# A change to a kernel

A Trainium2 kernel in raw Bass. Each change is traced through the code before it is run; then its result is given, and at the end why.

## The inputs

From the reference program:

~~~python
D_MODEL = 1024
BATCH = 1
SEQ = 256
DEPTH = 2
MIX_A = 512
SGU_GROUPS = 4
SGU_DG = MIX_A // SGU_GROUPS
CHUNK = 128
N_Q_HEADS = 8
N_KV_HEADS = 2
HEAD_DIM = 64
GQ = N_Q_HEADS // N_KV_HEADS
MIX_B = N_Q_HEADS * HEAD_DIM
MIX_WIDTH = MIX_A + MIX_B
WINDOW = 128
BLOCK = 128
N_BUCKETS = 32
MAX_DISTANCE = 128
D_FF = 2816
IN_COLS = 2 * MIX_A + MIX_B + 2 * N_KV_HEADS * HEAD_DIM
EPS = 1e-6
NEG_INF = -1e30
kernel_name = "hybrid_sgu_swa_macaron_encoder"
_drawn_inputs = setup_inputs
def setup_inputs(seed: int = 0) -> dict:
    key = jax.random.key(seed)
    ks = jax.random.split(key, 20)
    f = jnp.float32
    nrm = lambda k, shape, scale: jax.random.normal(k, shape, f) * scale
    gain = lambda k, shape: 1.0 + 0.05 * jax.random.normal(k, shape, f)
    return {
        "x": jax.random.normal(ks[0], (BATCH, SEQ, D_MODEL), f),
        "ffn1_norm": gain(ks[1], (DEPTH, D_MODEL)),
        "ffn1_w_in": nrm(ks[2], (DEPTH, D_MODEL, 2 * D_FF), D_MODEL ** -0.5),
        "ffn1_w_out": nrm(ks[3], (DEPTH, D_FF, D_MODEL), D_FF ** -0.5),
        "mix_norm": gain(ks[4], (DEPTH, D_MODEL)),
        "w_mix_in": nrm(ks[5], (DEPTH, D_MODEL, IN_COLS), D_MODEL ** -0.5),
        "sgu_norm": gain(ks[6], (DEPTH, MIX_A)),
        "sgu_w": nrm(ks[7], (DEPTH, SGU_GROUPS, CHUNK, CHUNK), 0.5 * CHUNK ** -0.5),
        "sgu_b": gain(ks[8], (DEPTH, SGU_GROUPS, CHUNK)),
        "q_norm": gain(ks[9], (DEPTH, HEAD_DIM)),
        "k_norm": gain(ks[10], (DEPTH, HEAD_DIM)),
        "sink": nrm(ks[11], (DEPTH, N_Q_HEADS), 0.5),
        "rel_bias": nrm(ks[12], (N_BUCKETS, N_Q_HEADS), 0.5),
        "w_mix_out": nrm(ks[13], (DEPTH, MIX_WIDTH, D_MODEL), MIX_WIDTH ** -0.5),
        "ffn2_norm": gain(ks[14], (DEPTH, D_MODEL)),
        "ffn2_w_in": nrm(ks[15], (DEPTH, D_MODEL, 2 * D_FF), D_MODEL ** -0.5),
        "ffn2_w_out": nrm(ks[16], (DEPTH, D_FF, D_MODEL), D_FF ** -0.5),
    }
def setup_inputs(seed=0):
    import zlib
    import numpy as np
    out = dict(_drawn_inputs(seed))
    spreads = {}
    factors = {'sgu_norm': 3.929, 'q_norm': 8.0, 'k_norm': 8.0, 'sink': 8.0}
    for name, (base, spread) in spreads.items():
        noise = np.random.default_rng([zlib.crc32(name.encode()), seed]).standard_normal(out[name].shape)
        drawn = base * np.exp(spread * noise) if base else spread * noise
        out[name] = __import__('jax').numpy.asarray(drawn.astype(out[name].dtype))
    for name, factor in factors.items():
        out[name] = (out[name] * factor).astype(out[name].dtype)
    return out
~~~

## The kernel

This version passes the check below. Parts that the changes do not touch are left out, as marked.

~~~python
from contextlib import ExitStack
import numpy as np
import concourse.bass as bass
from concourse import mybir
F32 = mybir.dt.float32
F32R = mybir.dt.float32r
BF16 = mybir.dt.bfloat16
ACT = mybir.ActivationFunctionType
ALU = mybir.AluOpType
AX_X = mybir.AxisListType.X
P = 128
EPS = 1e-6
NEG_INF = -1e30
WINDOW = 128
N_BUCKETS = 32
MAX_DISTANCE = 128
SLOTS = 5
RAW = 5
UNIT = 2048
FC = 256
OUT_TILES = (4, 6, 0, 2)
# ... lines 22 to 28 stand in the diff
    return {3: 3, 4: 3, 7: 7, 8: 7}.get(c)
def stage_made(s):
    def inner(c):
# ... lines 32 to 41 stand in the diff
        made.remove((s, "out", 0))
        made.insert(made.index((s, "in", 2, 0)) + 1, (s, "out", 0))
    return made
def whole(stage):
    out = []
    for L in range(LAYERS):
        out += stage(2 * L) + [(2 * L, "mix", n) for n in MIX] + stage(2 * L + 1)
    return out
MADE, USED = whole(stage_made), whole(stage_used)
NTH_MADE = {u: i for i, u in enumerate(MADE)}
NTH_USED = {u: i for i, u in enumerate(USED)}
def loads_of(u):
    if u[1] != "sum":
        return [u]
    return [(u[0], "sum", u[2], n) for n in {"B11": ("B11",), "T1": ("B12",), "T2": ("B22",), "B21": ("B21",)}.get(u[3], ())]
LAST_READ = {"B11": "T4", "B12": "T3", "B21": "T4", "B22": "B22"}
def freed_by(load):
    return load if load[1] != "sum" else (load[0], "sum", load[2], LAST_READ[load[3]])
def places():
    slot, before, count = {}, {}, {}
    holds = [None] * RAW
    turns = [0] * RAW
    for load in [x for u in MADE for x in loads_of(u)]:
        r = min(range(RAW), key=lambda i: (-1 if holds[i] is None else NTH_MADE[freed_by(holds[i])], i))
        before[load], slot[load] = holds[r], r
        holds[r] = load
        turns[r] += 1
        count[load] = turns[r]
    return slot, before, count
RAW_SLOT, RAW_BEFORE, RAW_COUNT = places()
RAW_OF = {"B11": "B11", "B21": "B21", "B22": "B22", "T1": "B11", "T2": "B11", "T4": "B11", "T3": "B12"}
HT_SLOT = {0: 0, 1: 1, 2: 0, 5: 1, 3: 0, 4: 1, 6: 0, 9: 1, 7: 0, 8: 1, 10: 0}
# ... lines 74 to 88 left out
SILU_ORDER = counts(lambda s: both((0, 1, 2, 5, 3, 6, 9, 7, 10)))
H_ORDER = SILU_ORDER
HT_ORDER = H_ORDER
# ... lines 92 to 95 left out
ADD_ORDER = counts(lambda s: [(c, n) for c in QUADS for n in ("T1", "T2", "T3", "T4")])
SNAP_ORDER = counts(lambda s: [(c, n) for c in QUADS for n in ("s1", "s2", "s3")])
# ... lines 98 to 122 left out
FILLS = ["k0", "k1", "q0", "q1", "p0a", "p0b", "p1a", "p1b", "p2a", "p2b", "p3a", "p3b"]
# ... lines 124 to 129 left out
def encoder(nc, x, ffn1_norm, ffn1_w_in, ffn1_w_out, mix_norm, w_mix_in, sgu_norm, sgu_w, sgu_b,
# ... lines 131 to 154 left out
    with ExitStack() as ctx:
# ... lines 156 to 178 left out
        s1, s2, s3 = xgs[0][:, 0, :], xgs[0][:, 1, :], xgs[1][:, 0, :]
# ... lines 180 to 250 left out
        h_done = sem("h_done")
# ... lines 252 to 330 left out
        def _(sp):
# ... lines 332 to 339 left out
            def load_in(s, c, u):
                def parts(dst):
                    d = dst.rearrange("p (k g n) -> p k g n", k=4, g=2)
                    for g in range(2):
                        yield d[:, :, g, :], w_in[s % 2][s // 2, :, 4 * u:4 * u + 4, g * DFF + c * FC:g * DFF + (c + 1) * FC]
                load((s, "in", c, u), parts)
            def load_block(s, c, name):
                def parts(dst):
                    d = dst.rearrange("p (k n) -> p k n", k=4)
                    k0, col = 4 * (name[1] == "2"), DFF * (name[2] == "2") + c * FC
                    for i in range(2):
                        yield d[:, 2 * i:2 * i + 2, :], w_in[s % 2][s // 2, :, k0 + 2 * i:k0 + 2 * i + 2, col:col + 2 * FC]
                load((s, "sum", c, name), parts)
# ... lines 353 to 362 left out
            def load_out(s, c):
                def parts(dst):
                    for kk in range(2):
                        yield dst[:, kk * D:(kk + 1) * D], w_out[s % 2][s // 2, :, 2 * c + kk, :]
                load((s, "out", c), parts)
# ... lines 368 to 390 left out
            def store_h(s, c):
                sp.wait_ge(h_turned, TRIP_ORDER[s, c])
                sp.dma_start(h_rows, h_turns).then_inc(h_stored, 16)
            def load_h(s, c):
                sp.wait_ge(h_stored, 16 * TRIP_ORDER[s, c])
                for g in range(4):
                    src = bass.AP(h_rows.tensor, g * P, [[2 * FC, 32], [32 * 2 * FC, 4], [1, P]])
                    sp.dma_start(h_cols[32 * g:32 * g + 32, :].rearrange("p (i n) -> p i n", i=4), src
                                 ).then_inc(h_loaded, 16)
            def store_g(s, c):
                sp.wait_ge(g_turned, TRIP_B_ORDER[s, c])
                sp.dma_start(g_rows, g_turns).then_inc(g_stored, 16)
# ... lines 403 to 413 left out
                    sp.wait_ge(x_stored[half], 16 * (n + 1))
                    for g in range(4):
                        src = bass.AP(x_rows.tensor, half * P * 512 + g * P, [[512, 32], [32 * 512, 4], [1, P]])
                        sp.dma_start(xgs[1][32 * g:32 * g + 32, half, :].rearrange("p (i n) -> p i n", i=4), src
                                     ).then_inc(x_back[half], 16)
            def ffn_weights(s, after):
                def inner(c):
                    load_in(s, c, 0)
                    load_in(s, c, 1)
                inner(1)
                load_out(s, 0)
                if s > 0:
                    load_in(s, 2, 0)
                    trip_of_x(s - 1)
                    load_in(s, 2, 1)
                else:
                    inner(2)
                load_block(s, 3, "B11")
                load_out(s, 1)
                if by_trip(s, 0):
                    store_h(s, 0)
                load_block(s, 3, "B12")
                if by_trip(s, 0):
                    load_h(s, 0)
                load_in(s, 5, 0)
                store_h(s, 1)
                load_block(s, 3, "B22")
                load_h(s, 1)
                load_out(s, 2)
                store_h(s, 2)
                load_in(s, 5, 1)
# ... lines 445 to 478 stand in the diff
                if after is not None:
                    after()
            sp.dma_start(xs[:, 0, :], x_tiles[0]).then_inc(x_loaded[0], 16)
            load_first(0, 0)
            load_first(0, 1, (0,))
            sp.dma_start(xs[:, 1, :], x_tiles[1]).then_inc(x_loaded[1], 16)
            load_first(0, 1, (1,))
            for L in range(DEPTH):
                ffn_weights(2 * L, lambda: load_mix(L, "KV", 3 * MIX_A, 4 * HD, 0))
                for name, col in (("Q", 2 * MIX_A), ("V", MIX_A), ("U", 0)):
                    for u in range(2):
                        load_mix(L, f"{name}{u}", col, MIX_A, 4 * u)
                for i in range(3):
                    load_mix_out(L, i)
                store_a(L, 0)
                load_mix_out(L, 3)
                load_a(L, 0)
                store_a(L, 1)
                load_in(2 * L + 1, 0, 0)
                load_a(L, 1)
                load_in(2 * L + 1, 0, 1)
                ffn_weights(2 * L + 1, (lambda: load_first(L + 1, 0)) if L < DEPTH - 1 else None)
                if L < DEPTH - 1:
                    load_first(L + 1, 1)
            for t, half in ((0, 0), (0, 1), (1, 0)):
                sp.wait_ge(x_new, n_x_new(DEPTH - 1, 2, t, half))
                cols = slice(half * 512, (half + 1) * 512)
                sp.dma_start(out_tiles[t][:, cols], xs[:, t, cols]).then_inc(stored, 16)
            sp.wait_ge(x_new, n_x_new(DEPTH - 1, 2, 1, 1))
            sp.dma_start(out_tiles[1][:, 512:768], xs[:, 1, 512:768]).then_inc(stored, 16)
            sp.wait_ge(stored, 80)
        @block.gpsimd
        def _(pool):
# ... lines 512 to 528 left out
                rsqrt(L, inv[:, t:t + 1], ms[:, t:t + 1], mean[:, 30 + t:31 + t], D, 1).then_inc(inv_done, 1)
            def norm(L, name, c0, groups, n):
                pool.wait_ge(sums_done, n_of(L, NORMED, name))
                rsqrt(L, rstd[:, c0:c0 + groups], sums[:, c0:c0 + groups], mean[:, c0:c0 + groups], n,
                      groups).then_inc(rstd_done, 1)
            inverse_rms(0, 0, 0)
            with nc.allow_non_contiguous_dma(reason="256 numbers, once"):
                pool.dma_start(rb[:, :], rel_bias.rearrange("b h -> h b")).then_inc(rb_loaded, 16)
            for r0, v in ((16, mix_norm), (32, ffn2_norm)):
                pool.dma_start(rows[r0:r0 + 2 * KT, :], v.rearrange("l (k p) -> (l k) p", p=P)).then_inc(rows_loaded, 16)
            for r0, v in ((48, q_norm), (50, k_norm)):
                pool.dma_start(rows[r0:r0 + 2, :].rearrange("l (a d) -> l a d", a=2),
                               v.unsqueeze(1).to_broadcast([DEPTH, 2, HD])).then_inc(head_rows_loaded, 16)
            pool.dma_start(rows[52:60, :], sgu_b.rearrange("l g p -> (l g) p")).then_inc(head_rows_loaded, 16)
            step(pool.memset(brow, NEG_INF))
            inverse_rms(0, 0, 1)
            pool.wait_ge(rb_loaded, 16)
            zero = WINDOW + P - 1
            for a, z, b in runs_of_buckets():
                last = pool.tensor_copy(brow[:, zero + a:zero + z], rb[:, b:b + 1].to_broadcast([NH, z - a]))
            step(last)
            pool.wait_ge(units_used, n_used((0, "out", 1)))
            pool.dma_start(bias_rows, brow.unsqueeze(1).to_broadcast([NH, COPIES, RELS])).then_inc(bias_stored, 16)
            for L in range(DEPTH):
                s = 2 * L
                if L == 0:
                    pool.wait_ge(bias_stored, 16)
                for j, u in enumerate([(s, "sum", 3, "B11"), (s, "sum", 3, "T2"), (s, "in", 5, 0), (s, "in", 6, 0)]):
                    pool.wait_ge(units_used, n_used(u))
                    pool.dma_start(ws[32 * j:32 * j + 32, :, :].rearrange("a g (i b) -> a (g i) b", b=32),
                                   sgu_w[L].rearrange("g (i a) q -> a (g i) q", a=32)[:, :, 32 * j:32 * j + 32]
                                   ).then_inc(mix_params, 16)
# ... lines 561 to 567 stand in the diff
                inverse_rms(L, 1, 0)
                inverse_rms(L, 1, 1)
                for t in range(2):
                    norm(L, f"K{t}", 2 * t, 2, HD)
                for t in range(2):
                    norm(L, f"Q{t}", 4 + 8 * t, NH, HD)
                for t in range(2):
                    norm(L, f"V{t}", 20 + 4 * t, NG, P)
                inverse_rms(L, 2, 0)
                inverse_rms(L, 2, 1)
                if L < DEPTH - 1:
                    inverse_rms(L, 3, 0)
                    inverse_rms(L, 3, 1)
        @block.scalar
        def _(act):
            def hi_of(u, cols=slice(0, UNIT)):
                if slot_before(u) is not None:
                    act.wait_ge(units_used, slot_before(u))
                return act.activation(w_hi[:, slot_of(u), cols], raw[:, raw_of(u), cols], ACT.Copy)
            def split(u):
                r, n = landed(u)
                act.wait_ge(unit_loaded[r], n)
                hi_of(u).then_inc(hi_ready, 1)
            def split_term(s, c, name):
                u = (s, "sum", c, name)
                if name[0] == "B":
                    split(u)
                    return
                act.wait_ge(terms_added, ADD_ORDER[s, c, name])
                hi_of(u).then_inc(hi_ready, 1)
            def split_first(L, p):
                u = (2 * L, "in", 0, p)
                act.wait_ge(first_loaded[p], 32 * (L + 1))
                hi_of(u, slice(0, UNIT // 2)).then_inc(half_hi, 1)
            def split_rest(L, p):
                u = (2 * L, "in", 0, p)
                r, n = landed(u)
                act.wait_ge(unit_loaded[r], n)
                act.activation(w_hi[:, slot_of(u), UNIT // 2:], raw[:, raw_of(u), UNIT // 2:], ACT.Copy).then_inc(hi_ready, 1)
            def silu(s, c, t):
                if t == 0:
                    act.wait_ge(gu_ready, GU_ORDER[s, c])
                else:
                    act.wait_ge(units_used, n_used((s, "in", c, 1)))
                if c == 0:
# ... lines 613 to 618 stand in the diff
                    act.wait_ge(sums_added, SUM_ORDER[s, c, "gate0"])
                    act.activation(s1, s1, ACT.Silu, scale=inv[:, 0:1]).then_inc(silu_done, 1)
                else:
                    act.wait_ge(units_used, n_used((s, "sum", c, "T4")))
                    act.wait_ge(h_done, H_ORDER[s, c + 2, 1])
                    act.activation(gate_pair, QUAD_BANKS[c][0][:, :], ACT.Silu, scale=inv[:, 1:2]).then_inc(silu_done, 1)
            def copy_sum(s, c, name):
                to, after = {"s1": (s1, "B11"), "s2": (s2, "T2"), "s3": (s3, "T3")}[name]
                act.wait_ge(units_used, n_used((s, "sum", c, after)))
                act.activation(to, QUAD_BANKS[c][0][:, :], ACT.Copy).then_inc(sums_copied, 1)
            def x_hi(s):
                for j, x_ in enumerate((x5, x7, x6, x3)):
                    act.wait_ge(x_combined, 4 * s + j + 1)
                    act.activation(xc[:, 0, j, :], x_, ACT.Copy).then_inc(xc_hi_done, 1)
            def take_hT(s, c, t):
                act.wait_ge(hT_psum, HT_PSUM_ORDER[s, c, t])
                if c == 10:
                    act.wait_ge(units_used, n_used((s, "out", 7)))
                act.activation(hT_hi[:, 0, :, t * P:(t + 1) * P],
                               HT[c][t][:, 0:FC].rearrange("p (k n) -> p k n", k=2), ACT.Copy).then_inc(hT_hi_done, 1)
            def round_h(s, c):
                act.wait_ge(h_loaded, 64 * TRIP_ORDER[s, c])
                if c in HT_BEFORE:
                    act.wait_ge(units_used, n_used((s, "out", HT_BEFORE[c])))
                for kk in range(2):
                    act.activation(h_as_tokens(hT_hi[:, HT_SLOT[c], kk, :]), h_as_loaded(h_cols, kk), ACT.Copy
                                   ).then_inc(hT_hi_done, 1)
            def round_pair(s, c, t):
                if t == 0:
                    act.wait_ge(units_used, n_used((s, "out", HT_BEFORE[c])))
                    act.wait_ge(g_loaded, 64 * TRIP_B_ORDER[s, c])
                else:
# ... lines 651 to 672 left out
            def ffn(L, f, after):
                s = 2 * L + f
                def made(c, u):
                    split((s, "in", c, u))
                def out(c):
                    split((s, "out", c))
                def term(c, name):
                    split_term(s, c, name)
                made(1, 0)
                if s == 0:
                    silu(s, 0, 0)
                    sum_squares(0, -1, 1)
                    silu(s, 0, 1)
                    made(1, 1)
                    out(0)
                else:
# ... lines 689 to 692 left out
                    made(1, 1)
                    silu(s, 0, 0)
                    take_xT_back(L, 2 * f)
                    out(0)
                    silu(s, 0, 1)
                if not by_trip(s, 0):
                    take_hT(s, 0, 0)
                    take_hT(s, 0, 1)
                made(2, 0)
                silu(s, 1, 0)
                silu(s, 1, 1)
                if by_trip(s, 0):
                    round_h(s, 0)
                made(2, 1)
                term(3, "B11")
                round_h(s, 1)
                out(1)
                x_hi(s)
                term(3, "T1")
                silu(s, 2, 0)
                made(5, 0)
                silu(s, 2, 1)
                term(3, "T2")
                copy_sum(s, 3, "s1")
                out(2)
                round_h(s, 2)
                term(3, "T3")
                made(5, 1)
                term(3, "B22")
                copy_sum(s, 3, "s2")
                term(3, "B21")
                copy_sum(s, 3, "s3")
# ... lines 725 to 769 stand in the diff
                elif L < DEPTH - 1:
                    split_first(L + 1, 0)
                    split_rest(L + 1, 0)
                silu(s, 10, 1)
                take_hT(s, 10, 0)
                if after is not None:
                    split(after[1])
                elif L < DEPTH - 1:
                    split_first(L + 1, 1)
                    split_rest(L + 1, 1)
                take_hT(s, 10, 1)
                if after is None and L == DEPTH - 1:
                    act.wait_ge(x_new, n_x_new(L, 2, 1, 1) + 1)
                    act.dma_start(out_tiles[1][:, 768:1024], xs[:, 1, 768:1024]).then_inc(stored, 16)
                    return
                sum_squares(L, 2 * f, 0)
                if after is None:
                    if L < DEPTH - 1:
                        take_xT(L, 3, 0)
                else:
                    take_xT(L, 1, 0)
                    split(after[2])
                if after is not None:
                    sum_squares(L, 2 * f, 1)
            def take(L, name, dst, func, width):
                t = int(name[-1])
                if t == 0:
                    act.wait_ge(proj_ready, n_of(L, PROJ, name[:-1]))
                else:
                    last = {"KV": "KV", "Q": "Q1", "V": "V1", "U": "U1"}[name[:-1]]
                    act.wait_ge(units_used, n_used((2 * L, "mix", last)))
                if name[:-1] == "KV":
# ... lines 802 to 896 left out
        def _(dve):
# ... lines 898 to 916 left out
            def add_term(s, c, name):
                to, other = {"T1": ("B11", "B12"), "T2": ("B11", "B22"), "T3": ("B12", "B22"), "T4": ("B11", "B21")}[name]
                r, n = landed((s, "sum", c, other))
                dve.wait_ge(unit_loaded[r], n)
                if name == "T3":
                    r, n = landed((s, "sum", c, to))
                    dve.wait_ge(unit_loaded[r], n)
                a, b = [raw[:, RAW_SLOT[s, "sum", c, x_], :] for x_ in (to, other)]
                dve.tensor_tensor(a, a, b, ALU.add).then_inc(terms_added, 1)
            def multiply(s, c, t):
                dve.wait_ge(silu_done, SILU_ORDER[s, c, t])
                up, silu_ = BANKS[c][t][:, FC:2 * FC], gate[:, t, :]
                if not by_trip(s, c):
                    dve.scalar_tensor_tensor(out=h[:, t, :], in0=up, scalar=0.5, in1=silu_, op0=ALU.mult, op1=ALU.mult
                                             ).then_inc(h_done, 1)
                    return
                for kk in range(2):
                    to = h_blocks.rearrange("p (g t k n) -> p t k g n", g=4, t=2, k=2)[:, t, kk, :, :]
                    last = dve.scalar_tensor_tensor(out=to, in0=up[:, kk * P:(kk + 1) * P].rearrange("p (g n) -> p g n", g=4),
                                                    scalar=0.5,
                                                    in1=silu_[:, kk * P:(kk + 1) * P].rearrange("p (g n) -> p g n", g=4),
                                                    op0=ALU.mult, op1=ALU.mult)
                last.then_inc(h_done, 1)
            def add_gate(s, c):
                dve.wait_ge(sums_copied, SNAP_ORDER[s, c, "s1"])
                dve.wait_ge(units_used, n_used((s, "sum", c, "B21")))
                dve.tensor_tensor(s1, s1, QUAD_BANKS[c][1][:, :], ALU.add).then_inc(sums_added, 1)
            def add_up(s, c, t):
                to, name, after = (s2, "s2", "B22") if t == 0 else (s3, "s3", "T3")
# ... lines 946 to 948 left out
            def multiply_pair(s, c, t):
# ... lines 950 to 955 left out
                up, silu_ = (s2, s1) if t == 0 else (s3, gate_pair)
# ... lines 957 to 962 left out
                last.then_inc(h_done, 1)
            def turn_h(s, c):
                dve.wait_ge(h_done, H_ORDER[s, c, 1])
                dve.transpose(h_turns, h_blocks).then_inc(h_turned, 1)
            def turn_g(s, c):
                dve.wait_ge(h_done, H_ORDER[s, c, 0])
# ... lines 969 to 1070 left out
            def ffn(L, f, after):
                s = 2 * L + f
                def made(c, u):
                    split((s, "in", c, u))
                def out(c):
                    split((s, "out", c))
                def term(c, name):
                    split((s, "sum", c, name))
                made(1, 0)
                if s == 0:
                    multiply(s, 0, 0)
                    multiply(s, 0, 1)
                    made(1, 1)
                    out(0)
                else:
                    made(1, 1)
                    take_xT_back(L, 2 * f)
                    multiply(s, 0, 0)
                    out(0)
                    multiply(s, 0, 1)
# ... lines 1091 to 1095 left out
                made(2, 0)
                if s == 0:
                    dve.wait_ge(rows_T, 2)
                    step(dve.tensor_copy(gall[:, 2 * KT:NROW], C0[:, 2 * KT:NROW]))
                    dve.sem_inc(gain_taken, 1)
                else:
                    dve.wait_ge(h_turned, TRIP_ORDER[s, 0])
                multiply(s, 1, 0)
                multiply(s, 1, 1)
                if by_trip(s, 0):
                    rest_h(s, 0)
                turn_h(s, 1)
                made(2, 1)
                combine_x(s)
                term(3, "B11")
                add_term(s, 3, "T1")
                rest_h(s, 1)
                out(1)
                rest_x(s)
                multiply(s, 2, 0)
                term(3, "T1")
                add_term(s, 3, "T2")
                multiply(s, 2, 1)
                turn_h(s, 2)
                made(5, 0)
                term(3, "T2")
                add_term(s, 3, "T3")
                out(2)
                rest_h(s, 2)
                term(3, "T3")
                add_term(s, 3, "T4")
                made(5, 1)
                term(3, "B22")
                term(3, "B21")
                add_up(s, 3, 1)
# ... lines 1131 to 1164 stand in the diff
                term(7, "B21")
                add_up(s, 7, 1)
# ... lines 1167 to 1173 stand in the diff
                made(10, 1)
# ... lines 1175 to 1190 stand in the diff
                elif L < DEPTH - 1:
                    split_first(L + 1, 0)
                    split_rest(L + 1, 0)
                multiply(s, 10, 1)
                take_hT(s, 10, 0)
                if after is not None:
                    split(after[1])
                elif L < DEPTH - 1:
                    split_first(L + 1, 1)
                    split_rest(L + 1, 1)
                take_hT(s, 10, 1)
                residual(L, 2 * f, 0)
                if after is None:
                    if L < DEPTH - 1:
                        take_xT(L, 3, 0)
                else:
                    take_xT(L, 1, 0)
                residual(L, 2 * f, 1)
                if after is not None:
                    split(after[2])
            def sum_of(L, name, c0, groups, n):
                dve.wait_ge(sq_done, n_of(L, NORMED, name))
                dve.tensor_reduce(sums[:, c0:c0 + groups], sq[:, 0:groups * n].rearrange("p (g n) -> p g n", g=groups),
                                  AX_X, ALU.add).then_inc(sums_done, 1)
            def scale_k(L, t):
                dve.wait_ge(rstd_done, n_of(L, NORMED, f"K{t}"))
                for g in range(2):
                    last = dve.tensor_scalar(kd[:, t, g, :].rearrange("p (a d) -> p a d", a=2),
                                             kv[:, t, g * HD:(g + 1) * HD].unsqueeze(1).to_broadcast([P, 2, HD]),
                                             rstd[:, 2 * t + g:2 * t + g + 1], None, ALU.mult)
                last.then_inc(k_normed, 1)
            def scale_q(L, t):
# ... lines 1223 to 1367 left out
        def _(pe):
# ... lines 1369 to 1402 left out
            def term_product(s, c, name, bank_):
                u = (s, "sum", c, name)
                j = {"T1": 0, "T3": 1, "T2": 2, "B22": 3}.get(name)
                split_ready(u)
                for k in range(4):
                    if j is None:
                        kx, t = {"B11": (k, 0), "B21": (4 + k, 0), "T4": (4 + k, 1)}[name]
# ... lines 1410 to 1412 left out
                    opened = name not in ("B11", "B21", "T1")
# ... lines 1414 to 1480 left out
                    for kk in range(2):
                        c = slice(kk * D + 512 + 256 * q, kk * D + 768 + 256 * q)
                        h_hi, h_lo = hT_hi[:, 0, kk, P:2 * P], hT_lo[:, 0, kk, P:2 * P]
                        pe.matmul(to, h_hi, w_hi[:, slot, c], start=q == 1 and kk == 0, stop=False, skip_group_check=q == 0)
                        pe.matmul(to, h_hi, w_lo[:, slot, c], start=False, stop=False, skip_group_check=q == 0)
                        last = pe.matmul(to, h_lo, w_hi[:, slot, c], start=False, stop=kk == 1, skip_group_check=q == 0)
                    last.then_inc(quarter_sum if q == 0 else units_used, 1)
            def ffn(L, f):
                s = 2 * L + f
                def enter(c, t, u):
                    last = project((s, "in", c, u), t, u, BANKS[c][t][:, :], 2 * FC)
                    if t == 0 and u == 1:
                        last.then_inc(gu_ready, 1)
                def enter_entry(t, u):
                    pe.wait_ge(xT_lo_done, n_tran(L, 2 * f, t, u))
                    enter(0, t, u)
                def transpose_h(c, t):
                    pe.wait_ge(h_done, H_ORDER[s, c, t])
                    for kk in range(2):
                        last = pe.transpose(HT[c][t][:, kk * P:(kk + 1) * P], h[:, t, kk * P:(kk + 1) * P], ident[:, :])
                    last.then_inc(hT_psum, 1)
                def leave(c, t, last_of_all=False):
                    if quad_of(c):
                        pe.wait_ge(hT_lo_done, HT_ORDER[s, quad_of(c), t])
                    else:
                        pe.wait_ge(hT_lo_done, HT_ORDER[s, c, 1 if by_trip(s, c) else t])
                    cols, i = slice(t * P, (t + 1) * P), HT_SLOT[c]
                    last = sum_out((s, "out", c), t, lambda kk: hT_hi[:, i, kk, cols], lambda kk: hT_lo[:, i, kk, cols],
                                   c == 0, last_of_all or c == 10, t == 1)
                    if t == 0 and c == 10:
                        last.then_inc(acc_ready, 1)
# ... lines 1512 to 1536 stand in the diff
                    pe.wait_ge(xc_lo_done, 4 * s + 4)
                    term_product(s, c, "B22", d)
                    pe.wait_ge(h_done, H_ORDER[s, c + 2, 0])
                    term_product(s, c, "B21", b)
                    pe.wait_ge(sums_copied, SNAP_ORDER[s, c, "s3"])
                    term_product(s, c, "T4", a)
                    pe.wait_ge(h_done, H_ORDER[s, c + 2, 1])
# ... lines 1544 to 1552 stand in the diff
                    enter(1, 1, 0)
                    transpose_h(0, 0)
                    transpose_h(0, 1)
                    enter(1, 0, 1)
                    other_rows()
                    enter(1, 1, 1)
                    pe.wait_ge(gain_taken, 2)
                    leave(0, 0)
                    leave(0, 1)
                    for t in range(2):
                        pe.wait_ge(h_done, H_ORDER[s, 0, t])
                        enter(2, t, 0)
                else:
                    enter_entry(0, 0)
                    enter_entry(0, 1)
                    enter(1, 0, 0)
                    enter(1, 0, 1)
                    enter_entry(1, 0)
                    enter_entry(1, 1)
                    enter(1, 1, 0)
                    enter(1, 1, 1)
                    for t in range(2):
                        pe.wait_ge(h_done, H_ORDER[s, 0, t])
                        enter(2, t, 0)
                    leave(0, 0)
                    leave(0, 1)
                enter(2, 0, 1)
# ... lines 1580 to 1586 stand in the diff
                transpose_h(10, 0)
                leave(7, 1)
                transpose_h(10, 1)
                leave(8, 0)
                leave(10, 0)
                leave(8, 1, f == 1 and L == DEPTH - 1)
                pe.wait_ge(x_new, n_x_new(L, 2 * f, 0, 1))
                pe.wait_ge(hT_lo_done, HT_ORDER[s, 10, 1])
                if f == 1:
                    if L < DEPTH - 1:
                        transpose_x(L, 3, 0)
                else:
                    transpose_x(L, 1, 0)
                final = (s, "out", 10)
                split_ready(final)
                for n in range(2):
                    if n == 1 and f == 1 and L == DEPTH - 1:
                        last_columns()
                        break
                    for kk in range(2):
                        last = products([acc[1][n][:, :]], hT_hi[:, 0, kk, P:2 * P], hT_lo[:, 0, kk, P:2 * P],
                                        slot_of(final), [slice(kk * D + n * 512, kk * D + (n + 1) * 512)],
                                        False, kk == 1, f == 1 and L == DEPTH - 1)
                    last.then_inc(half_sum if n == 0 else units_used, 1)
            def fill(L, name, blocks):
                n = FILLS.index(name)
                if n >= 2:
                    before = FILLS[n - 2]
                    if before in BY_DVE:
                        pe.wait_ge(tr_dve, n_of(L, BY_DVE, before))
                    else:
                        pe.wait_ge(tr_act, n_of(L, BY_ACT, before))
# ... lines 1619 to 1635 left out
            def probs_T(L, r):
                pe.wait_ge(probs_normed, L * 4 + (r + 1))
                first = FILLS.index(f"p{r}a")
                to = [TR[(first + part) % 2] for part in range(2)]
                for before in FILLS[first - 2:first]:
# ... lines 1641 to 1778 left out
~~~

## The check

Each version is built for the chip and then run in the instruction-level simulator with its race detector on. The run must end, and the outputs must be finite and agree with the reference within bounds. A version can fail by a data race, a semaphore race, a deadlock, NaN or inf, wrong values, a read of memory that it has not written, or a refusal by the build. The simulator fills memory that was never written with NaN and refuses most reads of bytes that still belong to an earlier tile.

## Change 1, to the kernel above

~~~diff
--- before.py
+++ after.py
@@ -22,7 +22,8 @@
 QUADS = (3, 7)
 SINGLES = (0, 1, 2, 5, 6, 9, 10)
 TERMS = ("B11", "T1", "T2", "T3", "B22", "B21", "T4")
-FIRST_OUT = {3: 1, 7: 4}
+FILLERS = {3: (("out", 1), ("in", 5, 0), ("out", 2), (("in", 5, 1),)),
+           7: (("out", 3), ("out", 4), ("in", 9, 0), (("out", 6), ("in", 9, 1)))}
 MIX = ("KV", "Q0", "Q1", "V0", "V1", "U0", "U1", "M0", "M1", "M2", "M3")
 LAYERS = 2
 def quad_of(c):
@@ -32,10 +33,11 @@
         return [(s, "in", c, 0), (s, "in", c, 1)]
     def quad(c):
         term = {n: (s, "sum", c, n) for n in TERMS}
-        return [term["B11"], (s, "out", FIRST_OUT[c]), term["T1"], (s, "in", c + 2, 0), term["T2"], (s, "out", c - 1), term["T3"],
-                (s, "in", c + 2, 1), term["B22"], term["B21"], term["T4"], (s, "in", c + 3, 0), (s, "out", c + 2),
-                (s, "in", c + 3, 1), (s, "out", c)]
-    return [*inner(0), *inner(1), (s, "out", 0), *inner(2), *quad(3), *quad(7), (s, "out", 8), (s, "out", 10)]
+        first, second, third, fourth = FILLERS[c]
+        return [term["B11"], (s, *first), term["T1"], (s, *second), term["T2"], (s, *third), term["T3"], *[(s, *x) for x in fourth],
+                term["B22"], term["B21"], term["T4"]]
+    return [*inner(0), *inner(1), (s, "out", 0), *inner(2), *quad(3), *inner(6), (s, "out", 5),
+            *quad(7), *inner(10), (s, "out", 9), (s, "out", 7), (s, "out", 8), (s, "out", 10)]
 def stage_used(s):
     made = stage_made(s)
     if s > 0:
@@ -445,34 +447,34 @@
                 load_h(s, 2)
                 load_block(s, 3, "B21")
                 load_in(s, 6, 0)
+                load_in(s, 6, 1)
+                store_h(s, 5)
                 load_out(s, 5)
-                load_in(s, 6, 1)
+                load_h(s, 5)
+                load_block(s, 7, "B11")
+                store_g(s, 3)
                 load_out(s, 3)
-                store_h(s, 5)
-                load_block(s, 7, "B11")
-                load_h(s, 5)
-                load_out(s, 4)
-                store_g(s, 3)
-                load_block(s, 7, "B12")
                 store_h(s, 3)
                 load_g(s, 3)
                 load_h(s, 3)
+                load_block(s, 7, "B12")
+                load_out(s, 4)
+                store_h(s, 6)
+                load_block(s, 7, "B22")
+                load_h(s, 6)
                 load_in(s, 9, 0)
-                load_block(s, 7, "B22")
                 load_out(s, 6)
-                store_h(s, 6)
                 load_in(s, 9, 1)
-                load_h(s, 6)
                 load_block(s, 7, "B21")
                 load_in(s, 10, 0)
+                load_in(s, 10, 1)
                 load_out(s, 9)
-                load_in(s, 10, 1)
+                store_h(s, 9)
                 load_out(s, 7)
-                store_h(s, 9)
+                load_h(s, 9)
                 load_out(s, 8)
-                load_h(s, 9)
+                store_g(s, 7)
                 load_out(s, 10)
-                store_g(s, 7)
                 store_h(s, 7)
                 load_g(s, 7)
                 load_h(s, 7)
@@ -561,7 +563,7 @@
                 pool.dma_start(sgain[:, :], sgu_norm[bass.ds(L, 1), :].partition_broadcast(P)[:, 0, :]).then_inc(mix_params, 16)
                 pool.dma_start(sinks[:, :], sink[bass.ds(L, 1), :].partition_broadcast(P)[:, 0, :]).then_inc(mix_params, 16)
                 for i, u in enumerate([(s, "sum", 7, "B22"), (s, "sum", 7, "B21"), (s, "sum", 7, "T4"), (s, "in", 10, 0),
-                                       (s, "out", 9), (s, "in", 10, 1), (s, "out", 7), (s, "out", 8)]):
+                                       (s, "in", 10, 1), (s, "out", 9), (s, "out", 7), (s, "out", 8)]):
                     pool.wait_ge(units_used, n_used(u))
                     src = bass.AP(bias_rows.tensor, P - 1 - COPIES * i, [[RELS - 1, COPIES], [COPIES * RELS, NH], [1, 3 * P]])
                     pool.dma_start(bias[COPIES * i:COPIES * (i + 1), :, :], src).then_inc(bias_loaded, 16)
@@ -613,6 +615,8 @@
                     act.wait_ge(inv_done, n_inv(s // 2, 2 * (s % 2), t))
                 if c == 1:
                     act.wait_ge(h_done, H_ORDER[s, 0, t])
+                if c in (6, 10) and t == 0:
+                    act.wait_ge(h_done, H_ORDER[s, c - 3, 1])
                 act.activation(gate[:, t, :], BANKS[c][t][:, 0:FC], ACT.Silu, scale=inv[:, t:t + 1]).then_inc(silu_done, 1)
             def silu_pair(s, c, t):
                 if t == 0:
@@ -725,45 +729,45 @@
                 term(3, "T4")
                 made(6, 0)
                 silu(s, 5, 0)
-                out(5)
                 silu(s, 5, 1)
                 made(6, 1)
+                out(5)
                 silu_pair(s, 3, 0)
+                term(7, "B11")
+                silu_pair(s, 3, 1)
+                round_h(s, 5)
                 out(3)
-                silu_pair(s, 3, 1)
-                term(7, "B11")
-                round_h(s, 5)
-                out(4)
+                silu(s, 6, 0)
                 term(7, "T1")
+                silu(s, 6, 1)
                 round_pair(s, 3, 0)
                 round_pair(s, 3, 1)
-                silu(s, 6, 0)
+                out(4)
+                term(7, "T2")
                 made(9, 0)
-                silu(s, 6, 1)
-                term(7, "T2")
+                round_h(s, 6)
+                term(7, "T3")
                 copy_sum(s, 7, "s1")
                 out(6)
-                round_h(s, 6)
-                term(7, "T3")
                 made(9, 1)
+                copy_sum(s, 7, "s2")
                 term(7, "B22")
-                copy_sum(s, 7, "s2")
                 term(7, "B21")
                 copy_sum(s, 7, "s3")
                 term(7, "T4")
                 made(10, 0)
                 silu(s, 9, 0)
-                out(9)
                 silu(s, 9, 1)
                 made(10, 1)
                 silu_pair(s, 7, 0)
+                out(9)
+                silu_pair(s, 7, 1)
                 out(7)
-                silu_pair(s, 7, 1)
+                round_h(s, 9)
                 out(8)
-                round_h(s, 9)
-                out(10)
                 round_pair(s, 7, 0)
                 round_pair(s, 7, 1)
+                out(10)
                 silu(s, 10, 0)
                 if after is not None:
                     split(after[0])
@@ -1131,34 +1135,34 @@
                 term(3, "T4")
                 made(6, 0)
                 multiply(s, 5, 0)
-                out(5)
                 multiply(s, 5, 1)
                 turn_h(s, 5)
                 add_up(s, 3, 0)
                 made(6, 1)
                 add_gate(s, 3)
+                out(5)
                 multiply_pair(s, 3, 0)
                 turn_g(s, 3)
-                out(3)
+                term(7, "B11")
                 multiply_pair(s, 3, 1)
-                term(7, "B11")
                 rest_h(s, 5)
                 turn_h(s, 3)
                 add_term(s, 7, "T1")
-                out(4)
+                out(3)
                 term(7, "T1")
+                multiply(s, 6, 0)
+                multiply(s, 6, 1)
                 add_term(s, 7, "T2")
                 rest_pair(s, 3, 0)
                 rest_pair(s, 3, 1)
-                multiply(s, 6, 0)
-                made(9, 0)
-                multiply(s, 6, 1)
                 turn_h(s, 6)
+                out(4)
                 term(7, "T2")
                 add_term(s, 7, "T3")
-                out(6)
+                made(9, 0)
                 rest_h(s, 6)
                 term(7, "T3")
+                out(6)
                 add_term(s, 7, "T4")
                 made(9, 1)
                 term(7, "B22")
@@ -1167,7 +1171,6 @@
                 term(7, "T4")
                 made(10, 0)
                 multiply(s, 9, 0)
-                out(9)
                 multiply(s, 9, 1)
                 turn_h(s, 9)
                 add_up(s, 7, 0)
@@ -1175,16 +1178,17 @@
                 add_gate(s, 7)
                 multiply_pair(s, 7, 0)
                 turn_g(s, 7)
-                out(7)
+                out(9)
                 multiply_pair(s, 7, 1)
-                out(8)
                 rest_h(s, 9)
                 turn_h(s, 7)
+                out(7)
                 if f == 0:
                     layer_gains(L)
-                out(10)
+                out(8)
                 rest_pair(s, 7, 0)
                 rest_pair(s, 7, 1)
+                out(10)
                 multiply(s, 10, 0)
                 if after is not None:
                     split(after[0])
@@ -1512,25 +1516,35 @@
                 def leave_both(c):
                     leave(c, 0)
                     leave(c, 1)
+                def enter_halves(c, u):
+                    for t in range(2):
+                        pe.wait_ge(h_done, H_ORDER[s, {5: 2, 9: 6}[c], t])
+                        enter(c, t, u)
                 def quad(c):
                     a, b, d = [x_[:, :] for x_ in QUAD_BANKS[c]]
                     term_product(s, c, "B11", a)
-                    leave_both(FIRST_OUT[c])
+                    leave_both({3: 1, 7: 3}[c])
                     if c == 3:
                         pe.wait_ge(h_done, H_ORDER[s, 1, 1])
                     else:
                         pe.wait_ge(sums_added, SUM_ORDER[s, 3, "gate0"])
                     pe.wait_ge(xc_lo_done, 4 * s + 1)
                     term_product(s, c, "T1", d)
-                    for t in range(2):
-                        pe.wait_ge(h_done, H_ORDER[s, c - 1, t])
-                        enter(c + 2, t, 0)
+                    if c == 3:
+                        enter_halves(c + 2, 0)
+                    else:
+                        leave_both(4)
                     pe.wait_ge(sums_copied, SNAP_ORDER[s, c, "s1"])
                     pe.wait_ge(xc_lo_done, 4 * s + 3)
                     term_product(s, c, "T2", a)
-                    leave_both(c - 1)
+                    if c == 3:
+                        leave_both(2)
+                    else:
+                        enter_halves(c + 2, 0)
                     pe.wait_ge(sums_copied, SNAP_ORDER[s, c, "s2"])
                     term_product(s, c, "T3", a)
+                    if c == 7:
+                        leave_both(6)
                     enter(c + 2, 0, 1)
                     enter(c + 2, 1, 1)
                     pe.wait_ge(sums_added, SUM_ORDER[s, c, "up1"])
@@ -1544,9 +1558,9 @@
                     enter(c + 3, 0, 0)
                     pe.wait_ge(sums_added, SUM_ORDER[s, c, "up0"])
                     enter(c + 3, 1, 0)
-                    leave_both(c + 2)
                     enter(c + 3, 0, 1)
                     enter(c + 3, 1, 1)
+                    leave_both(c + 2)
                 if s == 0:
                     enter_first()
                     enter(1, 0, 0)
@@ -1580,7 +1594,6 @@
                 enter(2, 1, 1)
                 pe.wait_ge(h_done, H_ORDER[s, 1, 0])
                 quad(3)
-                leave_both(3)
                 pe.wait_ge(silu_done, SILU_ORDER[s, 3, 1])
                 quad(7)
                 leave(7, 0)
~~~

### Trace

1. The hunks, in order.
 - `FILLERS` replaces `FIRST_OUT`. `stage_made` is reordered, which moves MADE/USED, the `w_hi`/`w_lo` slots (5), the RAW slots (5) and, for the moved units, the `units_used` and `hi_ready` counts.
 - SP: loads of chunks 6, 7, 9, 10 and outs 3 to 10 are permuted against `store_h`, `load_h`, `store_g`. This touches `raw`, `h_rows`, `h_cols`, `h_turned`, `h_stored`, `h_loaded`.
 - Pool: `(s, "in", 10, 1)` and `(s, "out", 9)` swap in the bias list.
 - `silu`: a new wait on `h_done` for c in (6, 10), t == 0, guarding `gate`.
 - ACT ffn: splits, silus and rounds are reordered.
 - DVE ffn, two hunks: splits, `multiply`, `add_term`, `rest_pair`, `turn_h` are reordered (`raw`, `h_blocks`, `h_turns`).
 - DVE, end of stage: outs 9, 7, 8, 10 move.
 - PE `quad`: `enter_halves` is new; the leave order changes; the outer `leave_both(3)` is removed.

2. MADE against the engines. With `FILLERS[3]`, quad 3 gives B11, out1, T1, in5_0, T2, out2, T3, in5_1, B22, B21, T4, as before. Then in6_0, in6_1, out5. Quad 7 gives B11, out3, T1, out4, T2, in9_0, T3, out6, in9_1, B22, B21, T4, then in10_0, in10_1, out9, out7, out8, out10. ACT's splits come in this order: `out(5)`, `term(7, "B11")`, `out(3)`, T1, `out(4)`, T2, `made(9, 0)`, T3, `out(6)`, `made(9, 1)`. DVE's do too, and so does PE: `leave_both({3: 1, 7: 3}[c])`, T1, `leave_both(4)`, T2, `enter_halves`, T3, `leave_both(6)`. The pool list has the new order of in10_1 and out9. The orders agree.

3. SP's load order against `places()`. Loads from MADE: B11, out3, B12 (for T1), out4, B22 (for T2), in9_0, none for T3, out6, in9_1, none for B22, B21. SP issues exactly that. RAW slots follow. Number quad 3's B11 as position 0. After B21 of chunk 3 the slots free at positions {10, 10, 6, 7, 8}. in6_0 takes the slot freed at 6 (T3), in6_1 the one at 7, out5 the one at 8, B11 of chunk 7 and out3 the two freed at T4. Then B12 takes in6_0's slot, out4 takes in6_1's, B22 takes out5's. Each predecessor is split before chunk 7's T1, so the slots alone do not block.

4. The stores mixed into the loads are the next question, since SP takes its waits in program order. `store_h(s, 5)` follows in6_0 and in6_1. DVE's `turn_h(s, 5)` needs `made(6, 0)` and both `multiply(s, 5, t)`; nothing there needs a later load. Closed. `store_g(s, 3)` follows the load of B11 of chunk 7; `turn_g(s, 3)` stands after `out(5)` and `multiply_pair(s, 3, 0)`, both fed by earlier loads. Closed. `store_h(s, 3)` needs `turn_h(s, 3)`, which stands after `term(7, "B11")`, `multiply_pair(s, 3, 1)` and `rest_h(s, 5)`; the loads of B11 and `load_h(s, 5)` are earlier on SP. Closed.

5. `store_h(s, 6)`. SP's new order is:
 `load_block(s, 7, "B12")`, `load_out(s, 4)`, `store_h(s, 6)`, `load_block(s, 7, "B22")`, `load_h(s, 6)`.
 `store_h` begins with `sp.wait_ge(h_turned, TRIP_ORDER[s, c])`. Which DVE instructions stand before `turn_h(s, 6)`? The new DVE order is `turn_h(s, 3)`, `add_term(s, 7, "T1")`, `out(3)`, `term(7, "T1")`, `multiply(s, 6, 0)`, `multiply(s, 6, 1)`, `add_term(s, 7, "T2")`, `rest_pair(s, 3, 0)`, `rest_pair(s, 3, 1)`, `turn_h(s, 6)`.
 `add_term` for T2 has `to, other = ("B11", "B22")`, and so executes `r, n = landed((s, "sum", c, other))` and `dve.wait_ge(unit_loaded[r], n)` for B22 of chunk 7.

6. Can either wait be met otherwise? For stage 0, chunk 0 does not go by trip (it is transposed on PE), so the turns made before DVE blocks are chunks 1, 2, 5, 3, four of them; chunk 6 is the fifth. The definition of `TRIP_ORDER` is left out, but it is a position in the turn order and the diff does not change it. A value of 4 for chunk 6 would let `store_h(s, 6)` send chunk 3's turned rows in the version that passes. `turn_h` is the printed increment of `h_turned`, one each. On the other side, the loads that count on B22's RAW slot are out5 and then B22 itself; B22 is the latest turn there, and the next load in that slot (10's out9, by the slot rule) is behind it on SP. No earlier load raises the count to B22's.

7. Could the load be issued by another engine? `load_block` is nested in SP's function beside `store_h`; the body of `load` is left out, but it is called at that point in SP's stream. The unmodified order had `load_block(s, 7, "B22")` before `store_h(s, 6)`, so its T2 sum did not depend on the turn. In quad 3 the similar `store_h(s, 1)` precedes B22 of chunk 3, but there `turn_h(s, 1)` stands before `combine_x` and both add_terms. The cycle in quad 7 is therefore: SP waits for `turn_h(s, 6)`; DVE, in order, waits at `add_term(s, 7, "T2")` for B22; B22 is behind SP's wait. It arises already in stage 0.

8. Is anything stopped before it? PE waits in `leave_both(3)` for `rest_pair(3, t)`, behind the same `add_term`; ACT reaches `silu(s, 6, 0)`, whose added wait `H_ORDER[s, 3, 1]` is met by `multiply_pair(s, 3, 1)`, before the T1 sum. `silu(s, 6, 1)` waits for in6_1, used by PE before quad 7. Both multiplies of 6 run. So DVE does reach the blocking wait.

9. `h_blocks`: `multiply(s, 6, 0)` now overwrites it before `rest_pair(3)`. Is `turn_h(s, 3)` finished reading? `add_term(s, 7, "T1")` follows that turn; ACT's T1 split waits on `terms_added`, and DVE's `term(7, "T1")` takes ACT's result before the multiply. The Trainium skill's Vector page says the next DVE operation does not start until the pipe empties. It also warns that this flush is no visibility fence for a read after a write; here a read precedes a write, and the round trip adds a wait. Closed.

10. The tail: `store_h(s, 9)` follows in10_1 and out9, while `turn_h(s, 9)` needs only `made(10, 0)` and multiplies. `load_h(s, 9)` stands after out7, whose RAW slot frees at T4 of chunk 7. No cycle there. PSUM bank maps are left out; no verdict rests on them.

11. Weighing: the slots, counts and gate wait hold, but the cycle between SP's `store_h(s, 6)` and DVE's `add_term(s, 7, "T2")` is met on every schedule in the first stage, before any output. The forecast is a hang.

Verdict before the run: it deadlocks (chance of passing: 3 in 100).

### Result

The version deadlocked.

~~~text
DeadlockException: Deadlock detected!
simulate(): machine quiescent with 11 timeline(s) still parked — deadlock:
  Core 0: DVE waits for SP, SP waits for DVE.
  Core 0: DVE is stuck at I-2472 (TensorTensor, kernel.py:929): unit_loaded1 (Sem118) is 128 and must be >= 160. SP I-157 (DMACopy, kernel.py:341) would add 16, but comes 1 instruction after I-155, where SP is stuck; 49 more instructions would add to it.
  Core 0: SP is stuck at I-155 (DMACopy, kernel.py:395): h_turned (Sem128) is 4 and must be >= 5. DVE I-2478 (StreamTranspose, kernel.py:970) would add 1, but comes 3 instructions after I-2472, where DVE is stuck; 26 more instructions would add to it.
  Core 0: PE is stuck at I-4380 (EventSemaphore, just before kernel.py:1377): hT_lo_done (Sem142) is 8 and must be >= 9. DVE I-2474 (TensorTensor, kernel.py:981) would add 1, but comes 1 instruction after I-2472, where DVE is stuck; 63 more instructions would add to it.
  Core 0: PL is stuck at I-946 (DMACopy, kernel.py:569): units_used (Sem124) is 22 and must be >= 31. PE I-4
~~~

## Trying a fix

Steps 5 to 7 found it: SP at I-155 needs `h_turned` 5 from I-2478, while DVE at I-2472 needs `unit_loaded1` 160 from I-157. The repair must issue B22's load before SP waits for that turn; reordering SP leaves DVE's new order whole.

~~~diff
--- before.py
+++ after.py
@@ -460,6 +460,6 @@
                 load_block(s, 7, "B12")
                 load_out(s, 4)
+                load_block(s, 7, "B22")
                 store_h(s, 6)
-                load_block(s, 7, "B22")
                 load_h(s, 6)
                 load_in(s, 9, 0)
~~~

B22 then waits only for out5's slot, split earlier, and `turn_h(s, 6)` needs no load behind `store_h(s, 6)`. MADE's load order and the RAW counts stay. `rest_pair(s, 3, 1)` still precedes the turn, so `h_turns` and `h_cols` are free. The risk is a fault that the hang hid: out5 now leaves after in6_1, and `round_pair` rests on a `HT_BEFORE` table that is left out. The traced orders agree, so a pass is likely. Chance of passing: 80 in 100.

The patched version passed the check.

The run confirms that the patch cures the fault: the cycle is gone and no second one showed. The patched version was not run on a chip. The patch gives up one line's placement, the B22 load between `store_h(s, 6)` and `load_h(s, 6)`; putting `load_in(s, 9, 0)` there instead is untested. That `h_turns` and `h_cols` are free rested on the left-out body of `rest_pair`. The 160 does not come from I-157 alone, as the try has it: I-157 adds 16 to 128, which gives 144, and B22's load has a second DMA for the other 16. The word "must" holds only while DVE's order is kept, since a turn placed before the T2 sum would also break this cycle.

## Why change 1 failed

A wait on an in-order queue holds back every load behind it, so what the awaited engine runs before the awaited increment must need none of those loads. Before the change, B22's load stood ahead of chunk 6's store on SP, and that protected the T2 sum.

The rule comes from the code and message. The Trainium skill's page on hangs lists unsatisfiable semaphore waits as a cause, so a chip would hang too (not run).

The trace in hindsight. The forecast was right. Steps 5 to 7 decided it.

Step 6 is false in "the loads that count on B22's RAW slot are out5 and then B22 itself": by `places()`, in stage 0 RAW slot 1 takes in0_1, in2_1, chunk 3's B22, out5 and chunk 7's B22. Five loads of 32 make 160. Its conclusion stands.

Step 7 rested on the left-out body of `load`; SP I-157 behind I-155 settles that. Step 6's left-out `TRIP_ORDER` is settled by 4 against 5. Step 8's PE wait agrees with `hT_lo_done` 8 against 9, likely `rest_pair(s, 3, 0)`. PL's 22 against 31 fits chunk 7's B11 used and B22 awaited. Step 9 rested on DVE's left-out `split`, and cited the pipe flush without the page's note that an instruction not held starts earlier. The patched version keeps that order of `h_blocks` accesses and passes.

To carry over. When waits and loads on one in-order queue, or the instructions of the engine waited for, are reordered, check for each wait that what precedes the awaited increment, on that engine or on an engine it waits for, needs no load queued behind that wait.
